# A change to a kernel

A Trainium2 kernel in Tile. Each change is traced through the code before it is run; then its result is given, and at the end why.

## The inputs

From the reference program:

~~~python
D_MODEL = 1024
BATCH = 1
SEQ = 512
DEPTH = 2
GRID_W = 64
CTX_LEN = 256
N_MIXERS = 2
N_MOD = 9
D_FF = 2816
GMLP_D_FF = 6 * D_MODEL
GMLP_HALF = GMLP_D_FF // 2
CHUNK = 128
GMLP_GROUPS = 8
HEAD_DIM = 128
N_HEADS = D_MODEL // HEAD_DIM
N_KV_HEADS = 2
Q_DIM = N_HEADS * HEAD_DIM
KV_DIM = N_KV_HEADS * HEAD_DIM
ROPE_THETA = 10000.0
Q_BLOCK = 128
LN_EPS = 1e-5
RMS_EPS = 1e-6
ALPHA = (2.0 * DEPTH) ** 0.25
BETA = (8.0 * DEPTH) ** -0.25
N_A = (DEPTH + 1) // 2
N_B = DEPTH // 2
kernel_name = "hybrid_gmlp_gqa_macaron_deepnorm_dit"
_drawn_inputs = setup_inputs
def setup_inputs(seed: int = 0) -> dict:
    key = jax.random.key(seed)
    ks = jax.random.split(key, 20)
    f32 = jnp.float32
    nrm = lambda k, shape, s: jax.random.normal(k, shape, f32) * s
    return {
        "x": nrm(ks[0], (BATCH, SEQ, D_MODEL), 1.0),
        "c": nrm(ks[1], (BATCH, D_MODEL), 1.0),
        "ctx": nrm(ks[2], (BATCH, CTX_LEN, D_MODEL), 1.0),
        "c_ctx": nrm(ks[3], (D_MODEL,), 1.0),
        "w_mod": nrm(ks[4], (DEPTH, D_MODEL, N_MOD * D_MODEL), D_MODEL ** -0.5),
        "b_mod": nrm(ks[5], (DEPTH, N_MOD * D_MODEL), 0.02),
        "ln_g": 1.0 + nrm(ks[6], (DEPTH, 3, D_MODEL), 0.02),
        "ln_b": nrm(ks[7], (DEPTH, 3, D_MODEL), 0.02),
        "ffn_w_in": nrm(ks[8], (DEPTH, 2, D_MODEL, 2 * D_FF), D_MODEL ** -0.5),
        "ffn_w_out": nrm(ks[9], (DEPTH, 2, D_FF, D_MODEL), BETA * D_FF ** -0.5),
        "gmlp_w_in": nrm(ks[10], (N_A, D_MODEL, GMLP_D_FF), D_MODEL ** -0.5),
        "gmlp_ln_g": 1.0 + nrm(ks[11], (N_A, GMLP_HALF), 0.02),
        "gmlp_ln_b": nrm(ks[12], (N_A, GMLP_HALF), 0.02),
        "gmlp_w_s": nrm(ks[13], (N_A, GMLP_GROUPS, CHUNK, CHUNK), CHUNK ** -0.5),
        "gmlp_b_s": 1.0 + nrm(ks[14], (N_A, GMLP_GROUPS, CHUNK), 0.02),
        "gmlp_w_out": nrm(ks[15], (N_A, GMLP_HALF, D_MODEL), BETA * GMLP_HALF ** -0.5),
        "attn_w_qkv": nrm(ks[16], (N_B, D_MODEL, Q_DIM + 2 * KV_DIM), D_MODEL ** -0.5),
        "attn_q_norm": 1.0 + nrm(ks[17], (N_B, HEAD_DIM), 0.02),
        "attn_k_norm": 1.0 + nrm(ks[18], (N_B, HEAD_DIM), 0.02),
        "attn_w_o": nrm(ks[19], (N_B, Q_DIM, D_MODEL), BETA * Q_DIM ** -0.5),
    }
def setup_inputs(seed=0):
    import zlib
    import numpy as np
    out = dict(_drawn_inputs(seed))
    spreads = {}
    factors = {'ctx': 6.167,
     'b_mod': 3.42,
     'gmlp_ln_g': 8.0,
     'gmlp_ln_b': 8.0,
     'gmlp_b_s': 8.0,
     'attn_q_norm': 8.0,
     'attn_k_norm': 8.0}
    for name, (base, spread) in spreads.items():
        noise = np.random.default_rng([zlib.crc32(name.encode()), seed]).standard_normal(out[name].shape)
        drawn = base * np.exp(spread * noise) if base else spread * noise
        out[name] = __import__('jax').numpy.asarray(drawn.astype(out[name].dtype))
    for name, factor in factors.items():
        out[name] = (out[name] * factor).astype(out[name].dtype)
    return out
~~~

## The kernel

This version passes the check below. Parts that the changes do not touch are left out, as marked.

~~~python
import concourse.bass as bass
import concourse.tile as tile
from concourse import bass_isa, mybir
from concourse.masks import make_identity
F32 = mybir.dt.float32
F32R = mybir.dt.float32r
AF = mybir.ActivationFunctionType
ALU = mybir.AluOpType
AX = mybir.AxisListType
P = 128
D = 1024
KD = D // P
LAT = 512
CTX = 256
NB_LAT = LAT // P
NB_CTX = CTX // P
NB = NB_LAT + NB_CTX
# ... lines 18 to 22 left out
GMLP_GROUPS = 8
HEAD_DIM = 128
N_HEADS = 8
N_KV = 2
GRID_W = 64
# ... lines 28 to 32 left out
class Backbone:
    def __init__(self, tc, io):
        self.tc, self.nc, self.io = tc, tc.nc, io
# ... lines 36 to 39 left out
            tc.tile_pool(name="main", bufs=1) as self.main,
# ... lines 41 to 45 left out
    def bank(self):
        return self.psum.tile([P, 512], F32, tag="ps", name="ps")
    def t3(self, *shape):
        return self.main.tile([P, *shape], F32, tag="t3", bufs=5, name="t3")
    def mid(self, *shape):
        return self.main.tile([P, *shape], F32R, tag="mid", bufs=4, name="mid")
    def raw(self, *shape):
        return self.main.tile([P, *shape], F32, tag="raw", bufs=4, name="raw")
    def sm(self, shape, name, bufs=4, dt=F32):
        if shape == [P]:
            name, bufs = "s512", 5
        elif shape == [2, P]:
            name, bufs = "s1024", 2
        return self.small.tile([P, *shape], dt, tag=name, name=name, bufs=bufs)
    def weight_order(self):
        io = self.io
# ... lines 62 to 79 left out
        for g in range(GMLP_GROUPS):
            for j in range(3 * g, 3 * g + 3):
                seq.append(wi[:, :, j * P : j * P + P])
            for j in range(3 * g, 3 * g + 3):
                seq.append(io["gmlp_w_out"][0][j * P : j * P + P, :])
        ffn(0, 1)
        ffn(1, 0)
        wq = io["attn_w_qkv"][0].rearrange("(k p) f -> p k f", p=P)
        for o in (1024, 0, 512):
            for q in range(4):
                seq.append(wq[:, 2 * q : 2 * q + 2, o : o + 512])
        for h in range(N_HEADS):
            seq.append(io["attn_w_o"][0][h * P : h * P + P, :])
        ffn(1, 1)
        self.wseq, self.wpos, self.wready = seq, 0, []
    def load_weight(self):
# ... lines 96 to 98 left out
        src = self.wseq[self.wpos]
        self.wpos += 1
        raw = self.raw(1024)
        dst = raw if len(src.shape) == 2 else raw[:, :].rearrange("p (a b) -> p a b", b=src.shape[2])
        nc.sync.dma_start(dst, src)
        w = self.main.tile([P, 2, 1024], F32R, tag="w", bufs=6, name="w")
        nc.scalar.copy(w[:, 0], raw)
        nc.vector.tensor_tensor(w[:, 1], raw, w[:, 0].bitcast(F32), ALU.subtract)
        self.wready.append(w)
    def next_weight(self):
        while len(self.wready) < PREFETCH + 1 and self.wpos < len(self.wseq):
# ... lines 110 to 116 stand in the diff
        nc, io = self.nc, self.io
        wm = io["w_mod"][l].rearrange("(k p) f -> p k f", p=P)
        is_gate = i % 3 == 2
        gate = None
        for half in range(2):
            o = i * D + half * 512
            acc = self.main.tile([P, 2, 512], F32, tag="acc", bufs=1, name="acc")
            if is_gate:
                nc.sync.dma_start(self.brow[0:1, :], io["b_mod"][l, o : o + 512].unsqueeze(0))
            for q in range(4):
                raw = self.raw(2, 512)
                nc.sync.dma_start(raw, wm[:, 2 * q : 2 * q + 2, o : o + 512])
                for kk in range(2):
                    k = 2 * q + kk
                    for c in range(nconds):
                        cs = self.cs[:, c * KD + k : c * KD + k + 1]
                        if k == 0 and not is_gate:
                            nc.vector.tensor_scalar(acc[:, c], raw[:, kk], cs, None, ALU.mult)
                        else:
                            prev = self.brow[:, :] if k == 0 else acc[:, c]
                            nc.vector.scalar_tensor_tensor(
                                acc[:, c], raw[:, kk], cs, prev, ALU.mult, ALU.add
                            )
                yield
            if is_gate:
                if gate is None:
                    gate = self.main.tile([P, 2, D], F32, tag="gate", bufs=1, name="gate")
# ... lines 144 to 148 left out
            else:
                for c in range(nconds):
                    bc = self.t3(512)
                    nc.gpsimd.partition_all_reduce(bc, acc[:, c], P, bass_isa.ReduceOp.add)
                    junk = self.sm([P], "junk", 2)
                    for kk in range(4):
                        j = i * KD + half * 4 + kk
                        nc.vector.scalar_tensor_tensor(
                            junk, bc[:, kk * P : kk * P + P], 1.0, self.ident, ALU.mult, ALU.mult,
                            accum_out=self.modT[l][:, c, j : j + 1],
# ... lines 159 to 166 left out
    def unit_gen(self):
        for sub in range(3 * DEPTH):
            l, i = sub // 3, 3 * (sub % 3)
            units = [(i, sub - 1), (i + 1, sub - 1), (i + 2, sub)]
# ... lines 171 to 175 left out
    def fill(self, n=1):
        for _ in range(n):
            next(self.filler, None)
# ... lines 179 to 182 left out
    def mod_vectors(self, l, i, nconds, prev):
        nc = self.nc
        A = self.sm([2, KD], "modA", 2)
        B = self.sm([2, KD], "modB", 2)
        shift = self.modT[l][:, 0:nconds, i * KD : (i + 1) * KD]
        scale = self.modT[l][:, 0:nconds, (i + 1) * KD : (i + 2) * KD]
        a, b = A[:, 0:nconds], B[:, 0:nconds]
        nc.vector.tensor_scalar(a, scale, 1.0, None, ALU.add)
        if prev is None:
            nc.vector.tensor_copy(b, shift)
        else:
            r = prev * KD
            bT = self.lnT[:, 1, r : r + KD].unsqueeze(1).to_broadcast([P, nconds, KD])
            gT = self.lnT[:, 0, r : r + KD].unsqueeze(1).to_broadcast([P, nconds, KD])
            nc.vector.tensor_tensor(b, a, bT, ALU.mult)
            nc.vector.tensor_tensor(b, b, shift, ALU.add)
            nc.vector.tensor_tensor(a, a, gT, ALU.mult)
        self.A, self.B = A, B
    def new_h(self):
        m = self.main
        self.hl = [m.tile([P, KD, LAT], F32R, tag="hA", bufs=2, name="hA") for _ in range(2)]
        self.hc = [m.tile([P, KD, CTX], F32R, tag="hB", bufs=2, name="hB") for _ in range(2)]
    def hblock(self, b):
        return (self.hl, b * P, 0) if b < NB_LAT else (self.hc, (b - NB_LAT) * P, 1)
    def make_h(self, b, halves=(0, 1)):
        nc = self.nc
        h, o, c = self.hblock(b)
        for half in halves:
# ... lines 211 to 219 stand in the diff
                s = slice(kk * P, kk * P + P)
                sc, bi = self.A[:, c, k : k + 1], self.B[:, c, k : k + 1]
                if kk % 2:
                    nc.scalar.activation(h32[:, s], ps[:, s], AF.Identity, bias=bi, scale=sc)
                else:
                    nc.vector.tensor_scalar(h32[:, s], ps[:, s], sc, bi, ALU.mult, ALU.add)
            hi = h[0][:, half * 4 : half * 4 + 4, o : o + P]
            lo = h[1][:, half * 4 : half * 4 + 4, o : o + P]
            src = h32[:, :].rearrange("p (k t) -> p k t", t=P)
            nc.scalar.copy(hi, src)
            nc.vector.tensor_tensor(lo, src, hi.bitcast(F32), ALU.subtract)
    def rstd(self, var, n, mul=None, eps=LN_EPS):
        nc = self.nc
        ve = self.sm([n], f"ve{n}")
        rs = self.sm([n], f"rs{n}")
        if mul is None:
            nc.vector.tensor_scalar(ve, var, eps, None, ALU.add)
        else:
# ... lines 238 to 258 stand in the diff
        nc.sync.dma_start(t, self.io[name][l, j].unsqueeze(0).to_broadcast([P, D]))
        if scale is not None:
            nc.scalar.mul(t, t, scale)
        return t
    def affine(self, l, j, blocks):
        nc = self.nc
        for name, op in (("ln_g", ALU.mult), ("ln_b", ALU.add)):
            row = self.ln_row(name, l, j, ALPHA)
            for b in range(blocks):
                for half in range(2):
                    s = slice(half * 512, half * 512 + 512)
                    nc.vector.tensor_tensor(self.z[b][:, s], self.z[b][:, s], row[:, s], op)
    def run_deferred(self):
# ... lines 272 to 296 stand in the diff
        for k in range(KD):
# ... lines 298 to 303 stand in the diff
        nc.scalar.copy(m[:, 0], t)
        nc.vector.tensor_tensor(m[:, 1], t, m[:, 0].bitcast(F32), ALU.subtract)
        return m
    def ffn(self, l, i, nblocks, fills, end):
        nc = self.nc
        ctx = nblocks > NB_LAT
        n = nblocks * P
        done = 0
        for ci, size in enumerate(FFN_CHUNKS):
            acts = []
            for f in range(size):
# ... lines 315 to 321 stand in the diff
                if ctx:
                    pc = self.bank()
                    self.in_proj(pc[:, 0:CTX], wg, self.hc)
                    self.in_proj(pc[:, CTX : 2 * CTX], wu, self.hc)
                    nc.scalar.activation(s[:, LAT:n], pc[:, 0:CTX], AF.Silu)
                    nc.vector.tensor_tensor(s[:, LAT:n], s[:, LAT:n], pc[:, CTX : 2 * CTX], ALU.mult)
                acts.append(self.act(self.split(s, n)))
                if done == 1:
                    self.run_deferred()
                self.fill(fills)
                done += 1
            if ci == 0:
# ... lines 334 to 347 stand in the diff
        nc, io = self.nc, self.io
        CC = GMLP_HALF // 512
# ... lines 350 to 367 stand in the diff
                nc.vector.bn_stats(vst[b][:, cc], v)
                nc.scalar.dma_start(spill[cc][b * P : b * P + P, :], v)
            if cc == 1:
                self.run_deferred()
            self.fill(fills)
        var = self.const.tile([P, NB], F32, name="v_var")
        mean = self.const.tile([P, NB], F32, name="v_mean")
        for b in range(NB):
            mv = self.sm([2], "mv")
# ... lines 377 to 379 left out
        rs = self.rstd(var, NB)
        nb = self.const.tile([P, NB], F32, name="v_nb")
        nc.vector.scalar_tensor_tensor(nb, mean, -1.0, rs, ALU.mult, ALU.mult)
        sg = [None]
        def group(g):
            wg = self.sm([P], "w_s", 2)
            nc.sync.dma_start(wg, io["gmlp_w_s"][0, g])
# ... lines 387 to 393 stand in the diff
            self.mm(ps[:, 0 : 2 * P], self.ones, wT, True, True)
            r = self.sm([P], "w_sR", 2)
            nc.vector.tensor_copy(r, ps[:, 0:P])
            nc.vector.tensor_tensor(r, r, ps[:, P : 2 * P], ALU.add)
            return wT, r, bs
        def normed(j):
            vr = self.t3(NB, P)
            src = spill[j // 4][:, (j % 4) * P : (j % 4) * P + P].rearrange("(b p) c -> p b c", p=P)
            nc.sync.dma_start(vr, src)
            for b in range(NB):
                nc.scalar.activation(
                    vr[:, b], vr[:, b], AF.Identity, bias=nb[:, b : b + 1], scale=rs[:, b : b + 1]
                )
            m = self.mid(2, NB, P)
# ... lines 408 to 419 stand in the diff
                    ps = self.bank()
                    for h in range(2):
                        b = 2 * bb + h
                        o = ps[:, h * 2 * P : (h + 1) * 2 * P]
                        self.mm(o, vn[:, 0, b], wT, True, False)
                        self.mm(o, vn[:, 1, b], wT, False, True)
                    mix.append(ps)
                wu = self.next_weight()
                pu, pc = self.bank(), self.bank()
                self.in_proj(pu, wu, self.hl)
                self.in_proj(pc[:, 0:CTX], wu, self.hc)
                base = self.sm([P], "base", 2)
                nc.vector.scalar_tensor_tensor(base, r, bch, bs, ALU.mult, ALU.add)
                S = self.t3(NB, P)
                bb3 = base[:, :].unsqueeze(1).to_broadcast([P, 2, P])
                for bb in range(NB // 2):
                    ph = mix[bb][:, :].rearrange("p (b s t) -> p b s t", s=2, t=P)
                    so = S[:, 2 * bb : 2 * bb + 2]
                    nc.vector.scalar_tensor_tensor(so, ph[:, :, 0], gch, bb3, ALU.mult, ALU.add)
                    nc.vector.scalar_tensor_tensor(so, ph[:, :, 1], gch, so, ALU.mult, ALU.add)
                u = self.t3(TOK)
                nc.scalar.activation(u[:, 0:LAT], pu, AF.Gelu)
# ... lines 442 to 474 stand in the diff
        cos = t[:, 0].unsqueeze(1).to_broadcast([P, nh, 64])
        sin = t[:, 1].unsqueeze(1).to_broadcast([P, nh, 64])
        x1, x2 = x[:, :, 0:64], x[:, :, 64:128]
        a, c = self.t3(nh, 64), self.t3(nh, 64)
        nc.vector.tensor_tensor(a, x2, sin, ALU.mult)
        nc.vector.tensor_tensor(c, x1, sin, ALU.mult)
        nc.vector.tensor_tensor(x1, x1, cos, ALU.mult)
        nc.vector.tensor_tensor(x1, x1, a, ALU.subtract)
        nc.vector.tensor_tensor(x2, x2, cos, ALU.mult)
# ... lines 484 to 616 stand in the diff
        make_identity(nc, self.ident)
        one = const.tile([P, 1], F32, name="one")
        nc.vector.memset(one, 1.0)
        self.ones = const.tile([P, P], F32R, name="ones")
        nc.scalar.copy(self.ones, one[:, :].to_broadcast([P, P]))
        self.mhalf = const.tile([P, 1], F32, name="mhalf")
# ... lines 623 to 625 left out
        self.cs = const.tile([P, 2 * KD], F32, name="cs")
        self.modT = [self.mod_tile(l) for l in range(DEPTH)]
        self.bmT = [const.tile([P, N_MOD * KD], F32, name=f"bmT{l}") for l in range(DEPTH)]
        self.lnT = const.tile([P, 2, DEPTH * 3 * KD], F32, name="lnT")
        self.sguT = const.tile([P, 48], F32, name="sguT")
        self.qk_gain = const.tile([P, 2, P], F32, name="qk_gain")
        self.rope_t = const.tile([P, NB_LAT, 2, 64], F32, name="rope_t")
        def columns(dst, srcs, func=None):
            rows = self.sm([P], "rows", 2)
            n = 0
            for s in srcs:
                m = s.shape[0]
# ... lines 638 to 644 stand in the diff
                nc.scalar.activation(dst, ps[:, 0:n], func)
        rowsof = lambda ap: ap.rearrange("(k p) -> k p", p=P)
        columns(self.cs, [rowsof(io["c"][0]), rowsof(io["c_ctx"])], AF.Silu)
        columns(self.bmT[0], [rowsof(io["b_mod"][0])])
        self.z = [self.main.tile([P, D], F32, tag="z", bufs=NB, name="z") for _ in range(NB)]
        self.start_mod()
        def rest():
            columns(self.bmT[1], [rowsof(io["b_mod"][1])])
            for t, name in enumerate(("ln_g", "ln_b")):
                columns(self.lnT[:, t], [rowsof(io[name].rearrange("l j d -> (l j d)"))])
            columns(self.sguT, [rowsof(io["gmlp_ln_g"][0]), rowsof(io["gmlp_ln_b"][0])])
            for t, name in enumerate(("attn_q_norm", "attn_k_norm")):
                nc.sync.dma_start(self.qk_gain[:, t], io[name].to_broadcast([P, P]))
            nc.sync.dma_start(self.rope_t, io["rope"].rearrange("(b p) s f -> p b s f", p=P))
        return rest
    def start_mod(self):
        nc, io = self.nc, self.io
        wm = io["w_mod"][0].rearrange("(k p) f -> p k f", p=P)
        cs = self.cs[:, :].rearrange("p (c k) -> p k c", k=KD)
        for half in range(2):
            if half == 0:
                order = [(0, 0), (1, 0)]
            else:
                order = [(0, 1), (1, 1)]
            for i, hf in order:
                o = i * D + hf * 512
                row = self.bank()
                for q in range(4):
                    raw = self.raw(2, 512)
                    nc.sync.dma_start(raw, wm[:, 2 * q : 2 * q + 2, o : o + 512])
                    for kk in range(2):
                        k = 2 * q + kk
                        self.mm(row[0:2, :], cs[:, k], raw[:, kk], k == 0, k == KD - 1)
                rs = self.t3(512)
# ... lines 679 to 687 stand in the diff
                    m,
                    ps[:, 0:8].rearrange("p (k c) -> p c k", c=2),
                    self.bmT[0][:, j : j + 4].unsqueeze(1).to_broadcast([P, 2, 4]),
                    ALU.add,
                )
            if half == 0:
                for b in range(NB_LAT):
                    nc.sync.dma_start(self.z[b], io["x"][0, b * P : b * P + P, :])
        for b in range(NB_CTX):
            nc.sync.dma_start(self.z[NB_LAT + b], io["ctx"][0, b * P : b * P + P, :])
    def body(self):
        nc, io = self.nc, self.io
# ... lines 700 to 705 stand in the diff
        self.new_h()
        for half in range(2):
            for b in range(NB):
                self.make_h(b, (half,))
        def premul():
            rest()
            for b in range(NB):
                nc.scalar.mul(self.z[b], self.z[b], ALPHA)
        self.deferred = [premul]
        plan = [
            (self.ffn, 0, 0, NB, 2),
            (self.gmlp, 0, 3, NB, 2),
            (self.ffn, 0, 6, NB, 2),
            (self.ffn, 1, 0, NB, 2),
            (self.attention, 1, 3, NB, 2),
            (self.ffn, 1, 6, NB_LAT, 2),
        ]
        for n, (f, l, i, blocks, fills) in enumerate(plan):
            self.sub = n
            nxt = plan[n + 1] if n + 1 < len(plan) else None
            end = End(self, l, i // 3, nxt)
            if f == self.ffn:
                f(l, i, blocks, fills, end)
            else:
                f(l, i, fills, end)
class End:
    def __init__(self, k, l, j, nxt):
        self.k, self.l, self.j, self.nxt = k, l, j, nxt
    def begin(self):
        k = self.k
        if self.nxt is None:
            self.g = k.ln_row("ln_g", self.l, self.j)
            self.b = k.ln_row("ln_b", self.l, self.j, tag="acc")
            return
        _, l, i, blocks, _ = self.nxt
# ... lines 741 to 759 stand in the diff
    Backbone(tc, io).run()
_INS = [
    "x", "c", "ctx", "c_ctx", "w_mod", "b_mod", "ln_g", "ln_b", "ffn_w_in", "ffn_w_out",
    "gmlp_w_in", "gmlp_ln_g", "gmlp_ln_b", "gmlp_w_s", "gmlp_b_s", "gmlp_w_out",
    "attn_w_qkv", "attn_q_norm", "attn_k_norm", "attn_w_o",
]
def rope_table():
    import numpy as np
    quarter = HEAD_DIM // 4
    freqs = (10000.0 ** (-np.arange(quarter, dtype=np.float32) / np.float32(quarter))).astype(np.float32)
    t = np.arange(LAT)
    rows, cols = (t // GRID_W).astype(np.float32), (t % GRID_W).astype(np.float32)
    ang = np.concatenate([rows[:, None] * freqs, cols[:, None] * freqs], axis=1)
    return np.ascontiguousarray(np.stack([np.cos(ang), np.sin(ang)], axis=1).astype(np.float32))
def kernel(**inputs):
# ... lines 775 to 778 left out
    arrays, io = {}, {}
    for name in _INS + ["rope"]:
        a = rope_table() if name == "rope" else np.ascontiguousarray(inputs[name])
        arrays[f"in_{name}_dram"] = a
        io[name] = nc.dram_tensor(
            f"in_{name}_dram", a.shape, mybir.dt.from_np(a.dtype), kind="ExternalInput"
        ).ap()
    io["out"] = nc.dram_tensor("out_0_dram", (1, LAT, D), F32, kind="ExternalOutput").ap()
# ... lines 787 to 790 left out
~~~

## The check

Each version is built for the chip and then run in the instruction-level simulator with its race detector on. The run must end, and the outputs must be finite and agree with the reference within bounds. A version can fail by a data race, a semaphore race, a deadlock, NaN or inf, wrong values, a read of memory that it has not written, or a refusal by the build. The simulator fills memory that was never written with NaN and refuses most reads of bytes that still belong to an earlier tile. Tile gives a tile its slot at its first write; tiles of one tag take their slots in the order in which the code first writes them, while other ready work may be reordered; a deadlock over slots is found when the kernel is built.

## Change 1, to the kernel above

~~~diff
--- before.py
+++ after.py
@@ -110,7 +110,10 @@
             self.load_weight()
         return self.wready.pop(0)
     def mm(self, out, lhsT, rhs, start, stop):
-        self.nc.tensor.matmul(out, lhsT, rhs, start=start, stop=stop)
+        self.tc.keep_in_program_order(self.nc.tensor.matmul(out, lhsT, rhs, start=start, stop=stop))
+    def tp(self, out, in_):
+        n = in_.shape[0]
+        self.tc.keep_in_program_order(self.nc.tensor.transpose(out, in_, self.ident[0:n, 0:n]))
     def mod_tile(self, l):
         return self.const.tile([P, 2, N_MOD * KD], F32, name=f"modT{l}")
     def mod_units(self, l, i, nconds):
@@ -211,9 +214,7 @@
             ps = self.bank()
             for kk in range(4):
                 k = half * 4 + kk
-                nc.tensor.transpose(
-                    ps[:, kk * P : kk * P + P], self.z[b][:, k * P : k * P + P], self.ident
-                )
+                self.tp(ps[:, kk * P : kk * P + P], self.z[b][:, k * P : k * P + P])
             h32 = self.t3(512)
             for kk in range(4):
                 k = half * 4 + kk
@@ -238,21 +239,16 @@
             nc.vector.tensor_scalar(ve, var, mul, eps, ALU.mult, ALU.add)
         nc.gpsimd.tensor_tensor(rs, ve, self.mhalf[:, 0:1].to_broadcast([P, n]), ALU.pow)
         return rs
-    def ln_stats(self, b):
-        nc = self.nc
-        st = self.sm([2, 6], "st")
-        for half in range(2):
-            nc.vector.bn_stats(st[:, half], self.z[b][:, half * 512 : half * 512 + 512])
+    def norm(self, b, st):
+        nc = self.nc
         mv = self.sm([2], "mv")
         nc.vector.bn_aggr(mv, st)
         rs = self.rstd(mv[:, 1:2], 1)
         nb = self.sm([1], "nb")
         nc.vector.scalar_tensor_tensor(nb, mv[:, 0:1], -1.0, rs, ALU.mult, ALU.mult)
-        return rs, nb
-    def norm(self, b):
-        nc = self.nc
-        rs, nb = self.ln_stats(b)
-        nc.scalar.activation(self.z[b], self.z[b], AF.Identity, bias=nb, scale=rs)
+        za, zb = self.z[b][:, 0:512], self.z[b][:, 512:1024]
+        nc.scalar.activation(za, za, AF.Identity, bias=nb, scale=rs)
+        nc.vector.tensor_scalar(zb, zb, rs, nb, ALU.mult, ALU.add)
     def ln_row(self, name, l, j, scale=None, tag="gb"):
         nc = self.nc
         t = self.main.tile([P, D], F32, tag=tag, bufs=1, name="ln_row")
@@ -272,25 +268,41 @@
         d, self.deferred = self.deferred, []
         for f in d:
             f()
-    def accumulate(self, b, acts, ws, gate, factor):
-        nc = self.nc
-        pss = [self.bank(), self.bank()]
+    def accumulate(self, b, acts, ws, gate, factor, last=False):
+        nc = self.nc
         n = len(acts)
-        for f, (act, w) in enumerate(zip(acts, ws)):
-            ahi, alo = act(b)
-            for half in range(2):
-                s = slice(half * 512, half * 512 + 512)
-                self.mm(pss[half], ahi, w[:, 0, s], f == 0, False)
-                self.mm(pss[half], ahi, w[:, 1, s], False, False)
-            for half in range(2):
-                s = slice(half * 512, half * 512 + 512)
-                self.mm(pss[half], alo, w[:, 0, s], False, f == n - 1)
         c = 0 if b < NB_LAT else 1
+        st = self.sm([2, 6], "st") if last else None
         for half in range(2):
             s = slice(half * 512, half * 512 + 512)
+            ps = self.bank()
+            for f, (act, w) in enumerate(zip(acts, ws)):
+                ahi, alo = act(b)
+                self.mm(ps, ahi, w[:, 0, s], f == 0, False)
+                self.mm(ps, ahi, w[:, 1, s], False, False)
+                self.mm(ps, alo, w[:, 0, s], False, f == n - 1)
             tmp = self.t3(512)
-            nc.vector.scalar_tensor_tensor(tmp, pss[half], factor, gate[:, c, s], ALU.mult, ALU.mult)
+            nc.vector.scalar_tensor_tensor(tmp, ps, factor, gate[:, c, s], ALU.mult, ALU.mult)
             nc.vector.tensor_tensor(self.z[b][:, s], self.z[b][:, s], tmp, ALU.add)
+            if last:
+                nc.vector.bn_stats(st[:, half], self.z[b][:, s])
+        return st
+    def out_proj(self, acts, ws, gate, factor, nblocks, end=None):
+        if end is None:
+            for b in range(nblocks):
+                self.accumulate(b, acts, ws, gate, factor)
+            return
+        end.begin()
+        for b in range(nblocks):
+            end.norm(b, self.accumulate(b, acts, ws, gate, factor, True))
+            if 0 < b <= NB_LAT:
+                end.make_h(b - 1)
+        if nblocks == NB_LAT:
+            end.make_h(NB_LAT - 1)
+        end.finish()
+    def hook(self):
+        if self.hooks:
+            self.hooks.pop(0)()
     def in_proj(self, out, w, h):
         whi = lambda k: w[:, 0, k * P : k * P + P]
         wlo = lambda k: w[:, 1, k * P : k * P + P]
@@ -298,6 +310,28 @@
             self.mm(out, whi(k), h[0][:, k, :], k == 0, False)
             self.mm(out, whi(k), h[1][:, k, :], False, False)
             self.mm(out, wlo(k), h[0][:, k, :], False, k == KD - 1)
+    def token_proj(self, blocks):
+        ws = [self.next_weight() for _ in range(4)]
+        banks = {b: self.bank() for b in blocks}
+        def part(q, b):
+            h, o, _ = self.hblock(b)
+            for kk in range(2):
+                k = 2 * q + kk
+                s = slice(kk * 512, kk * 512 + 512)
+                hh, hl = h[0][:, k, o : o + P], h[1][:, k, o : o + P]
+                self.mm(banks[b], hh, ws[q][:, 0, s], k == 0, False)
+                self.mm(banks[b], hh, ws[q][:, 1, s], False, False)
+                self.mm(banks[b], hl, ws[q][:, 0, s], False, k == KD - 1)
+        if self.hooks:
+            order = [blocks[:2], blocks[2:4], blocks[4:]]
+        else:
+            order = [blocks]
+        for group in order:
+            for q in range(4):
+                for b in group:
+                    part(q, b)
+            self.hook()
+        return [banks[b] for b in blocks]
     def split(self, t, n):
         nc = self.nc
         m = self.mid(2, n)
@@ -315,7 +349,9 @@
                 wg, wu = self.next_weight(), self.next_weight()
                 pg, pu = self.bank(), self.bank()
                 self.in_proj(pg, wg, self.hl)
+                self.hook()
                 self.in_proj(pu, wu, self.hl)
+                self.hook()
                 s = self.t3(n)
                 nc.scalar.activation(s[:, 0:LAT], pg, AF.Silu)
                 nc.vector.tensor_tensor(s[:, 0:LAT], s[:, 0:LAT], pu, ALU.mult)
@@ -334,14 +370,7 @@
                 self.need((l, i + 2))
             ws = [self.next_weight() for _ in range(size)]
             last = ci == len(FFN_CHUNKS) - 1
-            if last:
-                end.begin()
-            for b in range(nblocks):
-                self.accumulate(b, acts, ws, self.gates[(l, i + 2)], 0.5)
-                if last:
-                    end.block(b)
-            if last:
-                end.finish()
+            self.out_proj(acts, ws, self.gates[(l, i + 2)], 0.5, nblocks, end if last else None)
     def act(self, m):
         return lambda b: (m[:, 0, b * P : b * P + P], m[:, 1, b * P : b * P + P])
     def gmlp(self, l, i, fills, end):
@@ -350,18 +379,7 @@
         spill = [self.dram.tile([TOK, 512], F32, name=f"v_spill{cc}") for cc in range(CC)]
         vst = [self.const.tile([P, CC, 6], F32, name=f"vst{b}") for b in range(NB)]
         for cc in range(CC):
-            ws = [self.next_weight() for _ in range(4)]
-            banks = [self.bank() for _ in range(NB)]
-            for q in range(4):
-                for b in range(NB):
-                    h, o, _ = self.hblock(b)
-                    for kk in range(2):
-                        k = 2 * q + kk
-                        s = slice(kk * 512, kk * 512 + 512)
-                        hh, hl = h[0][:, k, o : o + P], h[1][:, k, o : o + P]
-                        self.mm(banks[b], hh, ws[q][:, 0, s], k == 0, False)
-                        self.mm(banks[b], hh, ws[q][:, 1, s], False, False)
-                        self.mm(banks[b], hl, ws[q][:, 0, s], False, k == KD - 1)
+            banks = self.token_proj(range(NB))
             for b in range(NB):
                 v = self.t3(512)
                 nc.scalar.activation(v, banks[b], AF.Gelu)
@@ -387,7 +405,7 @@
             bs = self.sm([P], "b_s", 2)
             nc.sync.dma_start(bs, io["gmlp_b_s"][0, g].unsqueeze(0).to_broadcast([P, P]))
             ps = self.bank()
-            nc.tensor.transpose(ps[:, 0:P], wg, self.ident)
+            self.tp(ps[:, 0:P], wg)
             wT = self.sm([2, P], "w_sT", 2, F32R)
             nc.scalar.copy(wT[:, 0], ps[:, 0:P])
             nc.vector.tensor_tensor(wT[:, 1], ps[:, 0:P], wT[:, 0].bitcast(F32), ALU.subtract)
@@ -408,12 +426,17 @@
             nc.scalar.copy(m[:, 0], vr)
             nc.vector.tensor_tensor(m[:, 1], vr, m[:, 0].bitcast(F32), ALU.subtract)
             return m
-        grp = group(0)
-        vn = normed(0)
+        grp = [group(0)]
+        vns = [normed(0)]
         for g in range(GMLP_GROUPS):
             acts = []
             for j in range(3 * g, 3 * g + 3):
-                wT, r, bs = grp
+                if j + 1 < 24:
+                    vns.append(normed(j + 1))
+                if j % 3 == 2 and g + 1 < GMLP_GROUPS:
+                    grp.append(group(g + 1))
+                vn = vns.pop(0)
+                wT, r, bs = grp[0]
                 gch, bch = self.sguT[:, j : j + 1], self.sguT[:, 24 + j : 25 + j]
                 mix = []
                 for bb in range(NB // 2):
@@ -442,33 +465,23 @@
                 nc.scalar.activation(u[:, LAT:TOK], pc[:, 0:CTX], AF.Gelu)
                 S2 = S[:, :, :].rearrange("p b t -> p (b t)")
                 nc.vector.tensor_tensor(u, u, S2, ALU.mult)
-                if j + 1 < 24:
-                    if (j + 1) % 3 == 0:
-                        grp = group(g + 1)
-                    vn = normed(j + 1)
                 acts.append(self.act(self.split(u, TOK)))
                 self.fill(fills)
+            grp.pop(0)
             if g == 0:
                 self.need((l, i + 2))
             ws = [self.next_weight() for _ in range(3)]
             last = g == GMLP_GROUPS - 1
-            if last:
-                end.begin()
-            for b in range(NB):
-                self.accumulate(b, acts, ws, self.gates[(l, i + 2)], 1.0)
-                if last:
-                    end.block(b)
-            if last:
-                end.finish()
-    def rms(self, ps, nh, gain, out):
+            self.out_proj(acts, ws, self.gates[(l, i + 2)], 1.0, NB, end if last else None)
+    def rms(self, x, nh, gain):
         nc = self.nc
         ss = self.sm([nh], f"ss{nh}")
         junk = self.sm([P], "junk", 2)
         for h in range(nh):
-            nc.scalar.activation(junk, ps[h], AF.Square, accum_out=ss[:, h : h + 1])
+            nc.scalar.activation(junk, x[:, h], AF.Square, accum_out=ss[:, h : h + 1])
         rs = self.rstd(ss, nh, mul=1.0 / HEAD_DIM, eps=RMS_EPS)
         for h in range(nh):
-            nc.vector.scalar_tensor_tensor(out[:, h], ps[h], rs[:, h : h + 1], gain, ALU.mult, ALU.mult)
+            nc.vector.scalar_tensor_tensor(x[:, h], x[:, h], rs[:, h : h + 1], gain, ALU.mult, ALU.mult)
     def rope(self, x, nh, b):
         nc = self.nc
         t = self.rope_t[:, b]
@@ -484,133 +497,148 @@
         nc.vector.tensor_tensor(x2, x2, c, ALU.add)
     def attention(self, l, i, fills, end):
         nc, io = self.nc, self.io
-        def project(blocks):
-            ws = [self.next_weight() for _ in range(4)]
-            banks = [self.bank() for _ in blocks]
-            for q in range(4):
-                for bk, b in zip(banks, blocks):
-                    h, o, _ = self.hblock(b)
-                    for kk in range(2):
-                        k = 2 * q + kk
-                        s = slice(kk * 512, kk * 512 + 512)
-                        hh, hl = h[0][:, k, o : o + P], h[1][:, k, o : o + P]
-                        self.mm(bk, hh, ws[q][:, 0, s], k == 0, False)
-                        self.mm(bk, hh, ws[q][:, 1, s], False, False)
-                        self.mm(bk, hl, ws[q][:, 0, s], False, k == KD - 1)
-            return banks
         kT = [self.mid(2, TOK) for _ in range(N_KV)]
         vv = [self.mid(2, NB, P) for _ in range(N_KV)]
         def transposed(src, dst):
             n = len(src)
             ps = self.bank()
             for x in range(n):
-                nc.tensor.transpose(ps[:, x * P : x * P + P], src[x], self.ident)
+                self.tp(ps[:, x * P : x * P + P], src[x])
             view = ps[:, 0 : n * P].rearrange("p (n t) -> p n t", t=P)
             nc.scalar.copy(dst[0], view)
             nc.vector.tensor_tensor(dst[1], view, dst[0].bitcast(F32), ALU.subtract)
-        banks = project(range(NB))
-        self.run_deferred()
+        banks = self.token_proj(range(NB))
+        ks = [self.t3(3, 256) for _ in range(2)]
         for b, ps in enumerate(banks):
-            k = self.sm([N_KV, P], "k_tok", 2)
-            self.rms([ps[:, h * P : h * P + P] for h in range(N_KV)], N_KV, self.qk_gain[:, 1], k)
+            nc.scalar.copy(ks[b // 3][:, b % 3], ps[:, 0:256])
             for h in range(N_KV):
                 pv = ps[:, 256 + h * P : 256 + h * P + P]
                 nc.scalar.copy(vv[h][:, 0, b], pv)
                 nc.vector.tensor_tensor(vv[h][:, 1, b], pv, vv[h][:, 0, b].bitcast(F32), ALU.subtract)
+        self.run_deferred()
+        self.fill(fills)
+        for b in range(NB):
+            k = ks[b // 3][:, b % 3].rearrange("p (h d) -> p h d", d=P)
+            self.rms(k, N_KV, self.qk_gain[:, 1])
             if b < NB_LAT:
                 self.rope(k, N_KV, b)
-            for h in range(N_KV):
+        qt = [self.main.tile([P, 2, N_HEADS, P], F32, tag="hB", bufs=2, name="q_tok") for _ in range(2)]
+        qview = lambda b, half: qt[b // 2][:, b % 2, half * 4 : half * 4 + 4]
+        def q_proj(half):
+            for b, ps in enumerate(self.token_proj(range(NB_LAT))):
+                nc.scalar.copy(qview(b, half), ps[:, :].rearrange("p (h d) -> p h d", d=P))
+        def q_norm(half, b):
+            q = qview(b, half)
+            self.rms(q, 4, self.qk_gain[:, 0])
+            self.rope(q, 4, b)
+        def q_transposed(half, b):
+            q = qview(b, half)
+            s = slice(half * 4, half * 4 + 4)
+            transposed([q[:, h] for h in range(4)], [qT[t][:, s, b * P : b * P + P] for t in range(2)])
+        q_proj(0)
+        for b in range(NB_LAT):
+            q_norm(0, b)
+        self.fill(fills)
+        for x in range(N_KV):
+            for b0 in (0, 3):
                 transposed(
-                    [k[:, h]],
-                    [kT[h][:, t, b * P : b * P + P].rearrange("p (n t) -> p n t", n=1) for t in range(2)],
+                    [ks[b0 // 3][:, b, x * P : x * P + P] for b in range(3)],
+                    [
+                        kT[x][:, t, b0 * P : (b0 + 3) * P].rearrange("p (n t) -> p n t", t=P)
+                        for t in range(2)
+                    ],
                 )
+        q_proj(1)
         self.fill(fills)
-        qt = [self.main.tile([P, 2, N_HEADS, P], F32, tag="hB", bufs=2, name="q_tok") for _ in range(2)]
-        for half in range(2):
-            banks = project(range(NB_LAT))
-            for b, ps in enumerate(banks):
-                q = qt[b // 2][:, b % 2, half * 4 : half * 4 + 4]
-                self.rms([ps[:, h * P : h * P + P] for h in range(4)], 4, self.qk_gain[:, 0], q)
-                self.rope(q, 4, b)
-            self.fill(fills)
         qT = [self.main.tile([P, N_HEADS, LAT], F32R, tag="hA", bufs=2, name="qT") for _ in range(2)]
-        for half in range(2):
-            for b in range(NB_LAT):
-                s = slice(half * 4, half * 4 + 4)
-                q = qt[b // 2][:, b % 2]
+        for b in range(NB_LAT):
+            q_transposed(0, b)
+        scale = HEAD_DIM ** -0.5
+        def scores(h, b):
+            kv = h // 4
+            p = self.t3(2, 384)
+            sc = [self.bank(), self.bank()]
+            s = slice(b * P, b * P + P)
+            mx = self.sm([2], "mx")
+            for half in range(2):
+                c = slice(half * 384, half * 384 + 384)
+                o = sc[half][:, 0:384]
+                self.mm(o, qT[0][:, h, s], kT[kv][:, 0, c], True, False)
+                self.mm(o, qT[0][:, h, s], kT[kv][:, 1, c], False, False)
+                self.mm(o, qT[1][:, h, s], kT[kv][:, 0, c], False, True)
+                nc.vector.tensor_reduce(mx[:, half : half + 1], o, AX.X, ALU.max)
+            nm = self.sm([1], "nm")
+            nc.vector.tensor_scalar(nm, mx[:, 0:1], mx[:, 1:2], -scale, ALU.max, ALU.mult)
+            su = self.sm([2], "su")
+            for half in range(2):
+                nc.scalar.activation(
+                    p[:, half], sc[half][:, 0:384], AF.Exp, bias=nm, scale=scale,
+                    accum_out=su[:, half : half + 1],
+                )
+            ri = self.sm([1], "ri")
+            nc.vector.tensor_tensor(ri, su[:, 0:1], su[:, 1:2], ALU.add)
+            nc.vector.reciprocal(ri, ri)
+            nc.vector.tensor_scalar(p, p, ri, None, ALU.mult)
+            return p
+        def probs(p, b, pT):
+            o = slice((b % 2) * P, (b % 2) * P + P)
+            for half in range(2):
                 transposed(
-                    [q[:, h] for h in range(half * 4, half * 4 + 4)],
-                    [qT[t][:, s, b * P : b * P + P] for t in range(2)],
+                    [p[:, half, x * P : x * P + P] for x in range(3)],
+                    [pT[t][:, 3 * half : 3 * half + 3, o] for t in range(2)],
                 )
-        scale = HEAD_DIM ** -0.5
+        def values(h, pair, pT, o_t):
+            kv = h // 4
+            po = self.bank()[:, 0 : 2 * P]
+            for t in range(NB):
+                self.mm(po, vv[kv][:, 0, t], pT[0][:, t], t == 0, False)
+                self.mm(po, vv[kv][:, 0, t], pT[1][:, t], False, False)
+                self.mm(po, vv[kv][:, 1, t], pT[0][:, t], False, t == NB - 1)
+            s = slice(pair * 2 * P, (pair + 1) * 2 * P)
+            hi, lo = o_t[:, 0, h % 2, s], o_t[:, 1, h % 2, s]
+            nc.scalar.copy(hi, po)
+            nc.vector.tensor_tensor(lo, po, hi.bitcast(F32), ALU.subtract)
+        units = [(h, b) for h in range(N_HEADS) for b in range(NB_LAT)]
+        ahead = 2
+        p_of, later = {}, []
+        for u in range(ahead):
+            p_of[units[u]] = scores(*units[u])
         for kv in range(N_KV):
             acts = []
             for h in range(4 * kv, 4 * kv + 4):
                 if h % 2 == 0:
                     o_t = self.main.tile([P, 2, 2, LAT], F32R, tag="w", bufs=6, name="o_t")
-                for pair in range(2):
-                    pT = [
-                        self.main.tile([P, NB, 2 * P], F32R, tag="hB", bufs=2, name="pT") for _ in range(2)
-                    ]
-                    for b in (2 * pair, 2 * pair + 1):
-                        p = self.t3(2, 384)
-                        sc = [self.bank(), self.bank()]
-                        s = slice(b * P, b * P + P)
-                        mx = self.sm([2], "mx")
-                        for half in range(2):
-                            c = slice(half * 384, half * 384 + 384)
-                            o = sc[half][:, 0:384]
-                            self.mm(o, qT[0][:, h, s], kT[kv][:, 0, c], True, False)
-                            self.mm(o, qT[0][:, h, s], kT[kv][:, 1, c], False, False)
-                            self.mm(o, qT[1][:, h, s], kT[kv][:, 0, c], False, True)
-                            nc.vector.tensor_reduce(mx[:, half : half + 1], o, AX.X, ALU.max)
-                        nm = self.sm([1], "nm")
-                        nc.vector.tensor_tensor(nm, mx[:, 0:1], mx[:, 1:2], ALU.max)
-                        nc.vector.tensor_scalar(nm, nm, -scale, None, ALU.mult)
-                        su = self.sm([2], "su")
-                        for half in range(2):
-                            nc.scalar.activation(
-                                p[:, half], sc[half][:, 0:384], AF.Exp, bias=nm, scale=scale,
-                                accum_out=su[:, half : half + 1],
-                            )
-                        ri = self.sm([1], "ri")
-                        nc.vector.tensor_tensor(ri, su[:, 0:1], su[:, 1:2], ALU.add)
-                        nc.vector.reciprocal(ri, ri)
-                        nc.vector.tensor_scalar(p, p, ri, None, ALU.mult)
-                        o = slice((b % 2) * P, (b % 2) * P + P)
-                        for half in range(2):
-                            transposed(
-                                [p[:, half, x * P : x * P + P] for x in range(3)],
-                                [pT[t][:, 3 * half : 3 * half + 3, o] for t in range(2)],
-                            )
-                    po = self.bank()[:, 0 : 2 * P]
-                    for t in range(NB):
-                        self.mm(po, vv[kv][:, 0, t], pT[0][:, t], t == 0, False)
-                        self.mm(po, vv[kv][:, 0, t], pT[1][:, t], False, False)
-                        self.mm(po, vv[kv][:, 1, t], pT[0][:, t], False, t == NB - 1)
-                    s = slice(pair * 2 * P, (pair + 1) * 2 * P)
-                    hi, lo = o_t[:, 0, h % 2, s], o_t[:, 1, h % 2, s]
-                    nc.scalar.copy(hi, po)
-                    nc.vector.tensor_tensor(lo, po, hi.bitcast(F32), ALU.subtract)
-                    self.fill(fills)
+                for b in range(NB_LAT):
+                    n = h * NB_LAT + b
+                    if n < NB_LAT:
+                        q_norm(1, n)
+                    elif n < 2 * NB_LAT:
+                        q_transposed(1, n - NB_LAT)
+                    if n + ahead < len(units):
+                        p_of[units[n + ahead]] = scores(*units[n + ahead])
+                    if b % 2 == 0:
+                        pT = [
+                            self.main.tile([P, NB, 2 * P], F32R, tag="hB", bufs=2, name="pT") for _ in range(2)
+                        ]
+                    probs(p_of.pop((h, b)), b, pT)
+                    if later:
+                        later.pop(0)()
+                    if b % 2 == 1:
+                        later.append(lambda h=h, b=b, pT=pT, o_t=o_t: values(h, b // 2, pT, o_t))
+                    if b % 2 == 1:
+                        self.fill(fills)
                 acts.append(
                     lambda b, o_t=o_t, x=h % 2: (
                         o_t[:, 0, x, b * P : b * P + P],
                         o_t[:, 1, x, b * P : b * P + P],
                     )
                 )
+            later.pop(0)()
             if kv == 0:
                 self.need((l, i + 2))
             ws = [self.next_weight() for _ in range(4)]
             last = kv == N_KV - 1
-            if last:
-                end.begin()
-            for b in range(NB_LAT):
-                self.accumulate(b, acts, ws, self.gates[(l, i + 2)], 1.0)
-                if last:
-                    end.block(b)
-            if last:
-                end.finish()
+            self.out_proj(acts, ws, self.gates[(l, i + 2)], 1.0, NB_LAT, end if last else None)
     def setup(self):
         nc, io, const = self.nc, self.io, self.const
         self.ident = const.tile([P, P], F32, name="ident")
@@ -638,7 +666,7 @@
                 nc.sync.dma_start(rows[n : n + m, :], s)
                 n += m
             ps = self.bank()
-            nc.tensor.transpose(ps[:, 0:n], rows[0:n, :], self.ident[0:n, 0:n])
+            self.tp(ps[:, 0:n], rows[0:n, :])
             if func is None:
                 nc.vector.tensor_copy(dst, ps[:, 0:n])
             else:
@@ -679,9 +707,7 @@
                 nc.vector.tensor_copy(rs[0:2, :], row[0:2, :])
                 ps = self.bank()
                 for kk in range(4):
-                    nc.tensor.transpose(
-                        ps[:, 2 * kk : 2 * kk + 2], rs[0:2, kk * P : kk * P + P], self.ident[0:2, 0:2]
-                    )
+                    self.tp(ps[:, 2 * kk : 2 * kk + 2], rs[0:2, kk * P : kk * P + P])
                 j = i * KD + hf * 4
                 m = self.modT[0][:, :, j : j + 4]
                 nc.vector.tensor_tensor(
@@ -700,6 +726,7 @@
         self.weight_order()
         self.gates, self.mod_done, self.deferred = {}, set(), []
         self.sub = 0
+        self.hooks = []
         rest = self.setup()
         self.filler = self.unit_gen()
         self.mod_vectors(0, 0, 2, None)
@@ -741,19 +768,22 @@
         k.need((l, i), (l, i + 1))
         k.mod_vectors(l, i, 2 if blocks > NB_LAT else 1, self.l * 3 + self.j)
         k.new_h()
-    def block(self, b):
+    def norm(self, b, st):
         k = self.k
-        k.norm(b)
+        k.norm(b, st)
         if self.nxt is None:
             z = k.z[b]
             k.nc.vector.tensor_tensor(z, z, self.g, ALU.mult)
             k.nc.vector.tensor_tensor(z, z, self.b, ALU.add)
-            k.nc.sync.dma_start(k.io["out"][0, b * P : b * P + P, :], k.z[b])
-        else:
-            k.make_h(b)
+            k.nc.sync.dma_start(k.io["out"][0, b * P : b * P + P, :], z)
+    def make_h(self, b):
+        if self.nxt is not None:
+            self.k.make_h(b)
     def finish(self):
         k = self.k
         if self.nxt is not None:
+            if self.nxt[3] > NB_LAT:
+                k.hooks = [lambda b=b: k.make_h(b) for b in range(NB_LAT, NB)]
             n = NB if self.l == 0 else NB_LAT
             k.deferred = [lambda: k.affine(self.l, self.j, n)]
 def backbone(tc, io):
~~~

### Trace

1. Hunks in order.
- `mm` and the new `tp` wrap PE instructions in `keep_in_program_order`.
- `make_h` transposes through `tp` into a "ps" bank.
- `norm` takes `st` and splits z's normalisation between ScalarE and VectorE.
- `accumulate` uses one bank per half and takes bn_stats; `out_proj`, `hook` and `token_proj` are new.
- `ffn` gains two hook calls.
- `gmlp` prefetches `normed(j+1)` (tag mid) and `group(g+1)` (tags s512, s1024).
- `rms` works in place on SBUF.
- `attention` holds `ks` in two t3 tiles, and puts `q_norm(1, ..)`, `q_transposed(1, ..)`, scores, probs and values into one software pipeline (tags hB, hA, ps, t3, w).
- setup and start_mod use `tp`; `End` splits into `norm`, `make_h` and `finish`, which sets `k.hooks`.

2. Hooks: is every block of h written before it is read? With 6 blocks, `if 0 < b <= NB_LAT` runs make_h for 0, 1, 2, 3 at b = 1..4. `finish` queues blocks 4 and 5. In ffn the first hook comes after `in_proj(pg, wg, self.hl)` and the second after the `pu` projection, both ahead of the first read of `self.hc`. In token_proj the groups are (0,1), (2,3), (4,5), with hooks after the first two, so blocks 4 and 5 exist before group three. After attention `nblocks == NB_LAT`: make_h runs for 0..2 in the loop, then 3, and no hooks are set as `nxt[3]` is 4. A and B change only at the next `end.begin()`. `run_deferred`, which rescales z, follows the hooks in ffn (`done == 1`), in gmlp (`cc == 1`) and in attention. Every read has its writer.

3. New norm: `st[:, half]` is written in both halves of `accumulate` before `bn_aggr`. z's halves are disjoint, and `rs` and `nb` are [P,1] operands. `tensor_scalar(nm, mx[:, 0:1], mx[:, 1:2], -scale, ALU.max, ALU.mult)` takes a pointer scalar and an immediate; the Trainium skill allows both forms of scalar on VectorE. The result is the negated scaled maximum, as the old two instructions gave.

4. gmlp rings. Tag mid has 4 slots: at j=2, act 0, act 1, vn 2 and normed 3 are live. `split(u, TOK)` for j=2 follows the mix matmuls that end vn 2, so it takes that slot. At j=3, normed(4) waits on out_proj's matmuls of group 0, which precede it. Tag s512 has 5: r and bs of g plus wg, bs, r of g+1 make 5; wg ends at its transpose, leaving room for `base`. Tag s1024 has 2, for the two wT tiles. It fits exactly.

5. Attention, t3 (5 slots): `ks` holds 2; rope's a and c make 4; a filler's bc makes 5. ks ends at the kT transposes, before any `scores`. Later p for three units plus a and c is 5, and a, c come first in the code with only two p live. No shortage follows from these lines.

6. Attention, hA: qT is first written by `q_transposed(0, b)` after `q_proj(1)`, the last reader of hl. Closed by that order.

7. Attention, hB (`bufs=2`). Occupants in turn are the two hc tiles, the two `q_tok` tiles and the pT pairs. hc's last reader is the K/V token_proj, ahead of `q_proj(0)`'s first write of qt. Question: does qt end before pT starts? Removed code transposed both halves of q into qT for all b before the first pT. Now half 1 is transposed inside the unit loop:
`if n < NB_LAT: q_norm(1, n)` and `elif n < 2 * NB_LAT: q_transposed(1, n - NB_LAT)`.
By hand:
- n=0 (h=0,b=0): q_norm(1,0); scores of unit 2; a new pT pair; `probs` transposes p to a bank, then `nc.scalar.copy(dst[0], view)` is the first write of pT[0].
- n=1: q_norm(1,1); probs into the same pair; values for pair 0 appended to `later`.
- n=2: q_norm(1,2); a second pT pair; probs; `later.pop(0)()` runs values(0, pair 0), whose PE matmuls read pT of the first pair.
- n=4: q_transposed(1,0) reads qt[0]; n=5 reads qt[0] again (b=1); n=6 and n=7 read qt[1].
So both slots of hB belong to qt until n=5 and n=7.

8. What does pT's first write at n=0 wait for? A free hB slot, so the release of qt[0] or qt[1]. The earliest release needs the transposes of `q_transposed(1, 1)` at n=5. Can those run ahead of n=0's probs? The transposes are issued by `tp`, and values' matmuls by `mm`; both are kept in program order on PE. values(0, pair 0) at n=2 precedes n=4's transposes and needs pT written. The chain is: pT write → qt release → PE transposes at n=5 → PE values at n=2 → pT write. That is a cycle.

9. Could a looser meaning of `keep_in_program_order`, whose definition is not printed, break the cycle? The bank tag says no: each `transposed` and each `values` takes a tile of tag "ps", and tiles of one tag are first written in code order. The `po` bank of values at n=2 is first written by a matmul reading pT, and the bank of q_transposed at n=4 may only be first written after it. The cycle remains without the PE order. The number of PSUM buffers does not matter here, nor does the data. The q_tok tiles are whole tiles, so the earlier end of half 0's reads frees nothing.

10. Remaining places. w ring: 4 weights per projection and o_t tiles follow the earlier sequence; PREFETCH is not printed. `later.pop(0)()` after each kv runs the last pair's values before out_proj's reads of o_t. Half 1 of qT is first needed by scores(4, 0), issued at n=14, well after n=7.

11. Weighing: hooks, norm and gmlp rings hold. The hB overlap is certain on every schedule and appears while slots are being assigned in the build, before the simulator could meet a value or a race. The forecast is a deadlock between the q_tok tiles and the first pT pair in tag hB.

Verdict before the run: it deadlocks (chance of passing: 4 in 100).

### Result

The version deadlocked.

~~~text
DeadlockException: Deadlock detected!
Tile ln_row_21594 (needed by I-21595, InstDMACopy from kernel.py::255) is waiting for a slot of tag 'gb' of pool 'main' (bufs=1); all of that tag's slots are held by ln_row_21583.
Tile pT_19418 (needed by I-19424, InstTensorCopy from kernel.py::508) is waiting for a slot of tag 'hB' of pool 'main' (bufs=2); all of that tag's slots are held by q_tok_18924, q_tok_18925.
Tile acc_19953 (needed by I-19956, InstTensorScalarPtr from kernel.py::137) is waiting for a slot of tag 'acc' (without tag= or offset=, a tile's tag is its name) of pool 'main' (bufs=1); all of that tag's slots are held by acc_19736.
Tile raw_20246 (needed by I-20247, InstDMACopy from kernel.py::131) is waiting for a slot of tag 'raw' (without tag= or offset=, a tile's tag is its name) of pool 'main' (bufs=4); all of that tag's slots are held by raw_19954, raw_20047, raw_20051, raw_20144.
If the tiles on a line above must be live at the same time, raise bufs= for their tag or give some of them another tag.
  line 817, in kernel: with tile.TileContext(nc) as tc:
~~~

## Trying a fix

Step 8 found it: pT_19418, the first probability tile, waits in tag hB (bufs=2) behind q_tok_18924 and q_tok_18925, still due their half-1 transposes. All q_tok reads must precede the first probs; both names keep the tag, so no space is added.

~~~diff
--- before.py
+++ after.py
@@ -554,4 +554,5 @@
         for b in range(NB_LAT):
             q_transposed(0, b)
+            q_norm(1, b)
         scale = HEAD_DIM ** -0.5
         def scores(h, b):
@@ -604,4 +605,6 @@
         for u in range(ahead):
             p_of[units[u]] = scores(*units[u])
+        for b in range(NB_LAT):
+            q_transposed(1, b)
         for kv in range(N_KV):
             acts = []
@@ -611,8 +614,4 @@
                 for b in range(NB_LAT):
                     n = h * NB_LAT + b
-                    if n < NB_LAT:
-                        q_norm(1, n)
-                    elif n < 2 * NB_LAT:
-                        q_transposed(1, n - NB_LAT)
                     if n + ahead < len(units):
                         p_of[units[n + ahead]] = scores(*units[n + ahead])
~~~

Both q_tok tiles now end before the first pT write, and neither their transposes nor the two early scores need pT. The next pT pair waits on the deferred values matmuls; the probs transposes ahead of them need only banks, so that turnover closes if the unprinted PSUM count allows three. Tag t3 holds at most three p tiles in the pipeline. The gb, acc and raw lines look like followers, though one could hide a second fault. A pass is expected. Chance of passing: 85 in 100.

The patched version passed the check.

The pass confirms that the `hB` cycle is gone and that no second fault stops the patched version; it was not run on a chip. "All q_tok reads must precede the first probs" is too strict: transposes issued before the `values` matmuls at n=2 would also free the slots, if the unprinted PSUM count leaves banks for them beside those that the waiting `probs` copies hold. The patch cures the fault but gives up interleaving half 1 of q with units 0 to 7. The new `q_norm` position was not tested alone.

## Why change 1 failed

A tile's last read must not sit behind work that needs the first write of the tile waiting for its slot. The rule comes from the code and the stated slot ordering. Before the change, the loop over both halves placed every q transpose before the first write of a `pT` tile, so the two users of `hB` never had to be live together.

On a chip. The build stops while the instructions are being ordered, so no program exists and nothing reaches a chip.

The trace in hindsight. Step 8 decided it, with step 7's hand run supplying the facts. Step 9 closed one escape, a weaker meaning of `keep_in_program_order`, through the bank tag. Recounted, t3 at most 5, mid at 4 slots, s512 at 5 and `scores(4, 0)` at n = 14 agree with the code. Step 10 left the `w` ring resting on the unprinted PREFETCH; the patched version keeps the change's use of that ring and passes. The `acc`, `raw` and `gb` waits were not foreseen; they went away with a patch that touches none of those tags, which fits knock-on stalls.

To carry over. When a software pipeline moves a tile's last reads into a loop that also first-writes another tile of the same tag, list by iteration the last read of each holder and the first write of each newcomer, and check that no in-order engine or code-ordered tag puts the last read that would free the slot behind work that needs the waiting first write.
